# Gate scratch regrouped by chunk pairs: store layout, reload path and gating multiply of the expert phase

A Trainium2 kernel in raw Bass, reviewed for correctness before it was run.

## The reference

~~~python
import math
import jax, jax.numpy as jnp
from jax import lax
import numpy as np
D_MODEL = 1024
BATCH = 1
SEQ = 512
DEPTH = 1
DEC_BATCH = 8
DEC_SEQ = 4
PAST_LEN = 4096
PAGE_SIZE = 128
N_HEADS_A = 4
D_A = D_MODEL
HEAD_DIM = D_A // N_HEADS_A
CHUNK = 64
D_B = D_MODEL
CONV_WIDTH = 3
N_KEYS = 128
N_EXPERTS = N_KEYS * N_KEYS
N_RHEADS = 8
D_KEY = 256
D_HALF = D_KEY // 2
TOPK = 16
TOKEN_BLOCK = 128
EPS = 1e-6
IN_COLS = 4 * D_A + 2 * N_HEADS_A + 3 * D_B + 2 * D_MODEL
kernel_name = "hybrid_mlstm_shortconv_peer_step"
def _split_points():
    sizes = (D_A, D_A, D_A, D_A, N_HEADS_A, N_HEADS_A, D_B, D_B, D_B, D_MODEL, D_MODEL)
    return tuple(np.cumsum(sizes)[:-1].tolist())
def rmsnorm(x, g):
    x32 = x.astype(jnp.float32)
    y = x32 * lax.rsqrt(jnp.mean(x32 * x32, axis=-1, keepdims=True) + EPS)
    return (y * g.astype(jnp.float32)).astype(x.dtype)
def mlstm_chunkwise(q, k, v, i_pre, logf, c0, n0, m0):
    b, s, h, d = q.shape
    L = math.gcd(s, CHUNK)
    nc = s // L
    def chunks_vec(t):
        return t.astype(jnp.float32).reshape(b, nc, L, h, d).transpose(1, 0, 3, 2, 4)
    def chunks_gate(t):
        return t.reshape(b, nc, L, h).transpose(1, 0, 3, 2)
    causal = jnp.tril(jnp.ones((L, L), dtype=bool))
    def step(carry, xs):
        c, n, m = carry
        qc, kc, vc, ic, fc = xs
        bcum = jnp.cumsum(fc, axis=-1)
        dmat = bcum[..., :, None] - bcum[..., None, :] + ic[..., None, :]
        dmat = jnp.where(causal, dmat, -jnp.inf)
        inter = bcum + m[..., None]
        m_row = jnp.maximum(inter, jnp.max(dmat, axis=-1))
        w = jnp.exp(dmat - m_row[..., None])
        a = jnp.exp(inter - m_row)
        sw = jnp.einsum('bhtd,bhsd->bhts', qc, kc) * w
        num = a[..., None] * jnp.einsum('bhvk,bhtk->bhtv', c, qc) + jnp.einsum('bhts,bhsv->bhtv', sw, vc)
        den = a * jnp.einsum('bhk,bhtk->bht', n, qc) + jnp.sum(sw, axis=-1)
        hout = num / jnp.maximum(jnp.abs(den), jnp.exp(-m_row))[..., None]
        m_new = m_row[..., -1]
        decay = jnp.exp(bcum[..., -1:] - bcum + ic - m_new[..., None])
        a_end = jnp.exp(bcum[..., -1] + m - m_new)
        c_new = a_end[..., None, None] * c + jnp.einsum('bhs,bhsv,bhsk->bhvk', decay, vc, kc)
        n_new = a_end[..., None] * n + jnp.einsum('bhs,bhsk->bhk', decay, kc)
        return (c_new, n_new, m_new), hout
    carry0 = (c0.astype(jnp.float32), n0.astype(jnp.float32), m0.astype(jnp.float32))
    xs = (chunks_vec(q), chunks_vec(k), chunks_vec(v), chunks_gate(i_pre), chunks_gate(logf))
    (c1, n1, m1), hs = lax.scan(step, carry0, xs)
    hs = hs.transpose(1, 0, 3, 2, 4).reshape(b, s, h, d)
    return hs, c1, n1, m1
def short_conv(u, buf, w):
    s = u.shape[1]
    ext = jnp.concatenate([buf.astype(u.dtype), u], axis=1)
    y = ext[:, 0:s] * w[0]
    for j in range(1, CONV_WIDTH):
        y = y + ext[:, j:j + s] * w[j]
    return y, ext[:, s:]
def hybrid_mixer(h, c0, n0, m0, buf0, w_in, b_if, head_norm, w_out_a, w_out_b, conv_w, w_o):
    bsz, s, _ = h.shape
    proj = jnp.einsum('bsd,dc->bsc', h, w_in)
    q, k, v, o, ig, fg, cb, cc, cx, ga, gb = jnp.split(proj, _split_points(), axis=-1)
    def heads(t):
        return t.reshape(bsz, s, N_HEADS_A, HEAD_DIM)
    i_pre = (ig + b_if[:N_HEADS_A]).astype(jnp.float32)
    logf = jax.nn.log_sigmoid((fg + b_if[N_HEADS_A:]).astype(jnp.float32))
    hcell, c1, n1, m1 = mlstm_chunkwise(heads(q), heads(k) * (HEAD_DIM ** -0.5), heads(v), i_pre, logf, c0, n0, m0)
    hn = hcell * lax.rsqrt(jnp.mean(hcell * hcell, axis=-1, keepdims=True) + EPS) * head_norm.astype(jnp.float32)
    ha = (jax.nn.sigmoid(heads(o).astype(jnp.float32)) * hn).astype(h.dtype).reshape(bsz, s, D_A)
    ya = jnp.einsum('bsc,cd->bsd', ha, w_out_a)
    conv_y, buf1 = short_conv(cc * cx, buf0, conv_w)
    yb = jnp.einsum('bsc,cd->bsd', cb * conv_y, w_out_b)
    merged = jax.nn.sigmoid(ga) * ya + jax.nn.sigmoid(gb) * yb
    out = jnp.einsum('bsd,de->bse', merged, w_o)
    return out, c1, n1, m1, buf1
def peer(h, w_query, keys1, keys2, expert_u, expert_v):
    shp = h.shape
    t = h.reshape(-1, D_MODEL)
    n_tok = t.shape[0]
    pad = (-n_tok) % TOKEN_BLOCK
    t = jnp.pad(t, ((0, pad), (0, 0)))
    blocks = t.reshape(-1, TOKEN_BLOCK, D_MODEL)
    def block_fn(xb):
        qb = jnp.einsum('td,dc->tc', xb, w_query).reshape(TOKEN_BLOCK, N_RHEADS, 2, D_HALF)
        s1 = jnp.einsum('thd,hkd->thk', qb[:, :, 0], keys1).astype(jnp.float32)
        s2 = jnp.einsum('thd,hkd->thk', qb[:, :, 1], keys2).astype(jnp.float32)
        v1, i1 = lax.top_k(s1, TOPK)
        v2, i2 = lax.top_k(s2, TOPK)
        cand = (v1[..., :, None] + v2[..., None, :]).reshape(TOKEN_BLOCK, N_RHEADS, TOPK * TOPK)
        cand_idx = (i1[..., :, None] * N_KEYS + i2[..., None, :]).reshape(TOKEN_BLOCK, N_RHEADS, TOPK * TOPK)
        best, pos = lax.top_k(cand, TOPK)
        idx = jnp.take_along_axis(cand_idx, pos, axis=-1)
        gate = jax.nn.softmax(best, axis=-1)
        u = expert_u[idx]
        act = jax.nn.gelu(jnp.einsum('thkd,td->thk', u, xb).astype(jnp.float32), approximate=False)
        vv = expert_v[idx]
        return jnp.einsum('thk,thkd->td', (gate * act).astype(xb.dtype), vv)
    out = lax.map(block_fn, blocks).reshape(-1, D_MODEL)[:n_tok]
    return out.reshape(shp)
def setup_inputs(seed: int = 0) -> dict:
    key = jax.random.key(seed)
    ks = jax.random.split(key, 24)
    f32 = jnp.float32
    nrm = lambda k, shp, sc: jax.random.normal(k, shp, f32) * sc
    return {
        "x_prompt": nrm(ks[0], (BATCH, SEQ, D_MODEL), 1.0),
        "x_sample": nrm(ks[1], (DEC_BATCH, DEC_SEQ, D_MODEL), 1.0),
        "state_mlstm_C": nrm(ks[2], (DEPTH, DEC_BATCH, N_HEADS_A, HEAD_DIM, HEAD_DIM), HEAD_DIM ** -0.5),
        "state_mlstm_n": nrm(ks[3], (DEPTH, DEC_BATCH, N_HEADS_A, HEAD_DIM), 0.1),
        "state_mlstm_m": nrm(ks[4], (DEPTH, DEC_BATCH, N_HEADS_A), 1.0),
        "state_conv": nrm(ks[5], (DEPTH, DEC_BATCH, CONV_WIDTH - 1, D_B), 1.0),
        "norm_mix": 1.0 + nrm(ks[6], (DEPTH, D_MODEL), 0.05),
        "w_in": nrm(ks[7], (DEPTH, D_MODEL, IN_COLS), D_MODEL ** -0.5),
        "b_if": jnp.concatenate([nrm(ks[8], (DEPTH, N_HEADS_A), 0.1),
                                 3.0 + nrm(ks[9], (DEPTH, N_HEADS_A), 0.5)], axis=-1),
        "head_norm": 1.0 + nrm(ks[10], (DEPTH, N_HEADS_A, HEAD_DIM), 0.05),
        "w_out_a": nrm(ks[11], (DEPTH, D_A, D_MODEL), D_A ** -0.5),
        "w_out_b": nrm(ks[12], (DEPTH, D_B, D_MODEL), D_B ** -0.5),
        "conv_w": nrm(ks[13], (DEPTH, CONV_WIDTH, D_B), CONV_WIDTH ** -0.5),
        "w_o": nrm(ks[14], (DEPTH, D_MODEL, D_MODEL), D_MODEL ** -0.5),
        "norm_ffn": 1.0 + nrm(ks[15], (DEPTH, D_MODEL), 0.05),
        "w_query": nrm(ks[16], (DEPTH, D_MODEL, N_RHEADS * D_KEY), D_MODEL ** -0.5),
        "sub_keys1": nrm(ks[17], (DEPTH, N_RHEADS, N_KEYS, D_HALF), D_HALF ** -0.5),
        "sub_keys2": nrm(ks[18], (DEPTH, N_RHEADS, N_KEYS, D_HALF), D_HALF ** -0.5),
        "expert_u": nrm(ks[19], (DEPTH, N_EXPERTS, D_MODEL), D_MODEL ** -0.5),
        "expert_v": nrm(ks[20], (DEPTH, N_EXPERTS, D_MODEL), N_RHEADS ** -0.5),
        "norm_final": 1.0 + nrm(ks[21], (D_MODEL,), 0.05),
    }
def reference(x_prompt, x_sample, state_mlstm_C, state_mlstm_n, state_mlstm_m, state_conv,
              norm_mix, w_in, b_if, head_norm, w_out_a, w_out_b, conv_w, w_o,
              norm_ffn, w_query, sub_keys1, sub_keys2, expert_u, expert_v, norm_final):
    xp, xs = x_prompt, x_sample
    cp_l, np_l, mp_l, bp_l = [], [], [], []
    cs_l, ns_l, ms_l, bs_l = [], [], [], []
    for l in range(DEPTH):
        mix_w = (w_in[l], b_if[l], head_norm[l], w_out_a[l], w_out_b[l], conv_w[l], w_o[l])
        hp = rmsnorm(xp, norm_mix[l])
        yp, cp, np_, mp, bp = hybrid_mixer(
            hp,
            jnp.zeros((BATCH, N_HEADS_A, HEAD_DIM, HEAD_DIM), jnp.float32),
            jnp.zeros((BATCH, N_HEADS_A, HEAD_DIM), jnp.float32),
            jnp.zeros((BATCH, N_HEADS_A), jnp.float32),
            jnp.zeros((BATCH, CONV_WIDTH - 1, D_B), hp.dtype),
            *mix_w)
        xp = xp + yp
        hs = rmsnorm(xs, norm_mix[l])
        ys, cs, ns, ms, bs = hybrid_mixer(hs, state_mlstm_C[l], state_mlstm_n[l], state_mlstm_m[l],
                                          state_conv[l], *mix_w)
        xs = xs + ys
        peer_w = (w_query[l], sub_keys1[l], sub_keys2[l], expert_u[l], expert_v[l])
        xp = xp + peer(rmsnorm(xp, norm_ffn[l]), *peer_w)
        xs = xs + peer(rmsnorm(xs, norm_ffn[l]), *peer_w)
        cp_l.append(cp.astype(state_mlstm_C.dtype)); np_l.append(np_.astype(state_mlstm_n.dtype))
        mp_l.append(mp.astype(state_mlstm_m.dtype)); bp_l.append(bp.astype(state_conv.dtype))
        cs_l.append(cs.astype(state_mlstm_C.dtype)); ns_l.append(ns.astype(state_mlstm_n.dtype))
        ms_l.append(ms.astype(state_mlstm_m.dtype)); bs_l.append(bs.astype(state_conv.dtype))
    y_prompt = rmsnorm(xp, norm_final)
    y_sample = rmsnorm(xs, norm_final)
    c_p = jnp.stack(cp_l, 0)
    n_p = jnp.stack(np_l, 0)
    m_p = jnp.stack(mp_l, 0)
    conv_p = jnp.stack(bp_l, 0)
    c_s = jnp.stack(cs_l, 0)
    n_s = jnp.stack(ns_l, 0)
    m_s = jnp.stack(ms_l, 0)
    conv_s = jnp.stack(bs_l, 0)
    return (y_prompt, y_sample, c_p, n_p, m_p, conv_p, c_s, n_s, m_s, conv_s)
_drawn_inputs = setup_inputs
def setup_inputs(seed=0):
    import zlib
    import numpy as np
    out = dict(_drawn_inputs(seed))
    spreads = {}
    factors = {}
    for name, (base, spread) in spreads.items():
        noise = np.random.default_rng([zlib.crc32(name.encode()), seed]).standard_normal(out[name].shape)
        drawn = base * np.exp(spread * noise) if base else spread * noise
        out[name] = __import__('jax').numpy.asarray(drawn.astype(out[name].dtype))
    for name, factor in factors.items():
        out[name] = (out[name] * factor).astype(out[name].dtype)
    return out
~~~

## The kernel before

This version passed the check below.

Parts that the change does not touch are left out, as marked.

~~~python
from contextlib import ExitStack
import concourse.bass as bass
from concourse import mybir
F32 = mybir.dt.float32
F32R = mybir.dt.float32r
U32 = mybir.dt.uint32
ALU = mybir.AluOpType
ACT = mybir.ActivationFunctionType
AX_X = mybir.AxisListType.X
P = 128
D = 1024
KT = D // P
SEQ = 512
NSEQ, DSEQ = 8, 4
NSAM = NSEQ * DSEQ
NTOK = SEQ + NSAM
HALF = NTOK // 2
H = 4
DH = D // H
HT = DH // P
SB = SEQ // P
NB = SB + 1
RH = 8
NKEY = 128
TOPK = 16
EPS = 1e-6
NEG = -3.0e38
CHUNKS = NKEY
RING = 4
T_Q, T_K, T_V, T_GB, T_GA, T_CONV = (KT * n for n in range(6))
T_WB, T_O, T_WA, T_WO, T_WQ = (T_CONV + KT * n for n in range(3, 8))
T_U = T_WQ + 2 * RH
T_VV = T_U + CHUNKS
T_END = T_VV + CHUNKS
AHEAD = RING - 1
ROUTE_TILES = 12
GTOK = 64
UNIT = 4
UNITS_PER_TILE = 4
STATES_PER_TILE = 2
GROUPS = SEQ // GTOK
TILES_PER_GROUP = GTOK // (UNIT * UNITS_PER_TILE)
LAST_TILES = NSAM // (UNIT * UNITS_PER_TILE)
GATE_TILES = GROUPS * TILES_PER_GROUP + LAST_TILES
PLAIN_TILES = CHUNKS - NB * ROUTE_TILES - GATE_TILES
assert PLAIN_TILES >= 2 * RING and ROUTE_TILES % RING == 0
assert NSEQ == STATES_PER_TILE * RING and H * RING == 2 * KT
DGROUPS = CHUNKS // 2
OUTS = {
    "o_y": (P, KT, NTOK), "o_cp": (H, P, HT, DH), "o_np": (P, H * HT), "o_mp": (H, 1),
    "o_convp": (P, KT, 2), "o_cs": (H * NSEQ, P, HT, DH), "o_ns": (P, H * HT, NSEQ),
    "o_ms": (H, NSEQ), "o_convs": (P, KT, NSEQ, 2),
}
def build(nc, x, wtiles, wgate, keysT, c0T, n0T, m0, conv0, vecs, bif, outs):
    ctx = ExitStack()
    with ctx:
        def sem(name):
            return ctx.enter_context(nc.semaphore(name))
        A = KT * NTOK * 4
# ... lines 60 to 81 left out
        G_MIX, G_HEAD, G_CONV, G_FFN, G_FINAL = 0, 1, 2, 5, 6
# ... lines 83 to 96 left out
        R = [R0 + k * A for k in range(8)]
        T0 = R0 + 8 * A
        TSIZE = nc.sbuf_usable_end - T0
        L0 = R[7] + 2 * D * 4
        def act_buf(name, k, dt=F32):
            return put(name, [P, KT, 2, HALF], dt, R[k])
        def flat(t):
            return t[:, :, :, :].rearrange("p k a b -> p k (a b)")
        X = act_buf("x_in", 0)
        H_hi, H_lo = act_buf("h_hi", 1, F32R), act_buf("h_lo", 2, F32R)
        Q, K = act_buf("q", 3), act_buf("k", 4)
        VT = act_buf("v_feature", 0)
        HN = act_buf("hn", 0)
# ... lines 110 to 115 left out
        SG = put("sg", [P, 2 * KT, 2, HALF], F32, R[5])
# ... lines 117 to 121 left out
        sq_ffn, sq_final = act_buf("sq_ffn", 3), act_buf("sq_final", 1)
        sq = [put(f"sq{n}", [P, 2, HALF], F32, T0 + n * 2176) for n in range(2)]
        rs = put("rs", [P, 2, HALF], F32, T0 + 2 * 2176)
        ht = [put(f"ht{n}", [P, 2, HALF], F32, T0 + (3 + n) * 2176) for n in range(2)]
        wg_raw = put("wg_raw", [P, KT, P], F32, T0 + 5 * 2176)
        wg_hi = put("wg_hi", [P, KT, P], F32R, R[3])
        wg_lo = put("wg_lo", [P, KT, P], F32R, R[3] + 4096)
        GB = R[5]
        grow = [put(f"grow{n}", [64, NTOK], F32, GB + n * 2176) for n in range(12)]
        M_row = put("m_stab", [H, NTOK], F32, T0)
        E_row = put("e_row", [H, NTOK], F32, T0 + 2176)
        W = [put(f"w_sc{n}", [P, SB * SEQ - P * (SB * (SB - 1) // 2)], F32, T0 + 4352 + n * 5120)
             for n in range(2)]
# ... lines 135 to 138 left out
        STR = 4
# ... lines 140 to 152 left out
        al_row = put("al_row", [H, NSAM], F32, T0 + 4352 + 10240)
        tmp = [put(f"tmp{n}", [P, 2, HALF], F32, T0 + n * 2176) for n in range(2)]
        cc_t = put("cc_t", [P, 2, HALF], F32, T0 + 2 * 2176)
        so_t = [put(f"so_t{n}", [P, 2, HALF], F32, T0 + (2 + n) * 2176) for n in range(2)]
        u_t = put("u_t", [P, 2, HALF], F32, T0 + 3 * 2176)
        y_t = put("y_t", [P, 2, HALF], F32, T0 + 4 * 2176)
        ext = put("ext", [P, NSEQ, 2 + DSEQ], F32, T0 + 5 * 2176)
        qT = [put(f"qT{n}", [P, 2, HALF], F32, T0 + n * 2176) for n in range(2)]
        keys_sb = put("keys_sb", [P, 2 * RH, NKEY], F32, R[6])
        S_all = put("s_all", [P, NB, 2 * RH, NKEY], F32, R[3])
        o = R[3] + NB * 2 * RH * NKEY * 4
        S_blk = put("s_blk", [P, 2 * RH, NKEY], F32, o)
        cand = put("cand", [P, RH, TOPK, TOPK], F32, o + 8192)
        eq = put("eq", [P, RH, TOPK, TOPK], F32, o + 2 * 8192)
        pr = put("pr", [P, RH, TOPK, TOPK], F32, o + 3 * 8192)
        assert o + 4 * 8192 <= R[3] + 77824
        A_ring = [put(f"a_ring{n}", [P, 2, HALF], F32, T0 + n * 2176) for n in range(4)]
        t1 = T0 + 4 * 2176
        small = {}
        for name, shape, dt in (
            ("val", [P, 2 * RH, TOPK], F32), ("ind", [P, 2 * RH, TOPK], U32), ("indf", [P, 2 * RH, TOPK], F32),
            ("best", [P, RH, TOPK], F32), ("pos", [P, RH, TOPK], U32), ("posw", [P, RH, TOPK], U32),
            ("posf", [P, RH, TOPK], F32), ("e1", [P, RH, TOPK], F32), ("e2", [P, RH, TOPK], F32),
            ("gate", [P, RH, TOPK], F32), ("zsum", [P, RH], F32),
        ):
            small[name] = put(name, shape, dt, t1)
            t1 += shape[1] * (shape[2] if len(shape) > 2 else 1) * 4
        assert t1 <= nc.sbuf_usable_end
        G_st = [put(f"g_st{n}", [P, NKEY, GTOK], F32, R[3] + n * 32768) for n in range(2)]
        oh = R[3] + 65536
        O2 = [put(f"o2_{n}", [P, UNIT, NKEY], F32, oh + n * 4096) for n in range(2)]
        A1 = [put(f"a1_{n}", [P, UNIT, NKEY], F32, oh + n * 4096 + 2048) for n in range(2)]
        ch = R[3] + 77824
        i1T = put("i1T", [P, NTOK], F32, ch)
        i2T = put("i2T", [P, NTOK], F32, ch + 2176)
        gT = put("gT", [P, NTOK], F32, ch + 2 * 2176)
        assert ch + 3 * 2176 <= R[3] + 5 * A
        PA = [put(f"pa{n}", [P, 2, HALF], F32, R[3] + n * 2176) for n in range(4)]
        PG = [put(f"pg{n}", [P, 2, HALF], F32, R[3] + (4 + n) * 2176) for n in range(4)]
        P_hi = [put(f"p_hi{n}", [P, 2, HALF], F32R, R[4] + n * 2176) for n in range(4)]
        P_lo = [put(f"p_lo{n}", [P, 2, HALF], F32R, R[4] + (4 + n) * 2176) for n in range(4)]
        assert TSIZE >= 15 * 1024, TSIZE
        A_dram = nc.dram_tensor("a_scratch", (CHUNKS, P, NTOK), F32).ap()
        G_dram = nc.dram_tensor("g_scratch", (CHUNKS, P, NTOK), F32).ap()
        pair = [ctx.enter_context(nc.psum_tensor(f"pair{n}", [P, 1024], F32)) for n in range(4)]
        pv = [t[:, :].rearrange("p (a b) -> p a b", a=2)[:, :, 0:HALF] for t in pair]
        def bank(n):
            return pair[n // 2][:, 512 * (n % 2):512 * (n % 2) + 512]
        x_in = [sem(f"x_loaded{k}") for k in range(KT)]
        consts_in = sem("consts_loaded")
        wg_in = sem("gate_weights_loaded")
        raw_in = [sem(f"raw_loaded{r}") for r in range(RING)]
        hi_made = sem("weights_hi_made")
        lo_made = sem("weights_lo_made")
        tile_done = sem("tile_done")
        out_used = sem("out_used")
        masks_step, masks_made = sem("masks_step"), sem("masks_made")
        sq_made, sq_used, ssq_done, std_made = sem("sq_made"), sem("sq_used"), sem("ssq_done"), sem("std_made")
        ht_made, hh_made, hl_made = sem("ht_made"), sem("hh_made"), sem("hl_made")
        wg_hi_made, wg_lo_made, gate_done = sem("wg_hi_made"), sem("wg_lo_made"), sem("gate_done")
        gate_act = sem("gate_act")
        gate_neg = sem("gate_neg")
        rows_made = sem("rows_made")
        row_args = sem("row_args")
        dve_chain = sem("dve_chain")
# ... lines 218 to 225 left out
        cout_made, cout_stored, n_used = sem("cout_made"), sem("cout_stored"), sem("n_used")
        sam_zero = sem("sam_zero")
        sb_done, sam_al, sam_arg, sam_exp, sam_sw = (sem("sam_bcast_done"), sem("sam_alpha"), sem("sam_arg"),
                                                     sem("sam_exp"), sem("sam_sw"))
        c0_in = [sem(f"c0_in{n}") for n in range(STR)]
        upd_done, cn_made = sem("upd_done"), sem("cn_made")
        cn_stored = [sem(f"cn_stored{n}") for n in range(STR)]
        km_made, sam_num = sem("km_made"), sem("sam_num")
        sam_abs, sam_hout, sam_sq, sam_rms, sam_std, sam_hn = (sem("sam_abs"), sem("sam_hout"), sem("sam_sq"),
                                                               sem("sam_rms"), sem("sam_std"), sem("sam_hn"))
        t_made, t_hi, t_lo = sem("t_made"), sem("t_hi"), sem("t_lo")
        cc_used = sem("cc_used")
        xa_in = sem("x_again_loaded")
        keys_in = sem("keys_loaded")
        sc_done, sc_used = sem("scores_done"), sem("scores_used")
        blk_made, blk_used = sem("block_copied"), sem("block_used")
        sm_arg, sm_exp, choice_made = sem("softmax_arg"), sem("softmax_exp"), sem("choice_made")
        ct_done, ct_used = sem("choice_turned"), sem("choice_kept")
        onehot_made, g_done, g_used = sem("onehot_made"), sem("gate_units_done"), sem("gate_units_used")
        g_stored = [sem(f"g_stored{n}") for n in range(2)]
        a_stored = [sem(f"a_stored{n}") for n in range(4)]
        ag_in = [sem(f"ag_in{n}") for n in range(4)]
        p_made, p_hi_made, p_lo_made = sem("p_made"), sem("p_hi_made"), sem("p_lo_made")
        down_done, y_used = sem("down_done"), sem("y_used")
        y_made, stored = sem("y_made"), sem("stored")
        block = ctx.enter_context(nc.Block())
        @block.sync
        def _(sp):
            for k in range(KT):
                sp.dma_start(flat(X)[:, k, :], x[:, k, :]).then_inc(x_in[k], 16)
            for dst, src in ((vec[:, :, :], vecs), (bias_if[:, :], bif), (m0_sb[:, :], m0),
                             (conv0_sb[:, :, :, :], conv0), (n0_sb[:, :, :], n0T)):
                sp.dma_start(dst, src).then_inc(consts_in, 16)
            sp.dma_start(wg_raw[:, :, :], wgate).then_inc(wg_in, 16)
            def load_tile(group, r):
                sp.dma_start(w_raw[r][:, :, :], wtiles[group * RING + r]).then_inc(raw_in[r], 16)
            def load_tiles(first, last):
                with sp.Fori(first, last) as i:
                    for r in range(RING):
                        sp.wait_ge(lo_made, i * RING + (r - RING + 1))
                        load_tile(i, r)
            for r in range(RING):
                load_tile(0, r)
# ... lines 269 to 274 left out
            def states(i, last):
                for r in range(RING):
                    sp.wait_ge(lo_made, i * RING + (T_GB + r + 1))
                    load_tile(i + (T_GB // RING + 1), r)
                    for u in range(STATES_PER_TILE * r, STATES_PER_TILE * (r + 1)):
                        sp.wait_ge(cn_made, i * NSEQ + (u + 3))
                        sp.dma_start(outs["o_cs"][i * NSEQ + u], cn_ring[u % STR][:, :, :]).then_inc(cn_stored[u % STR], 16)
                        if not last or u + STR < NSEQ:
                            load_c0(i, u + STR)
            for u in range(STR):
                load_c0(0, u)
            with sp.Fori(0, H - 1) as i:
                states(i, False)
            states(H - 1, True)
            load_tiles((T_CONV + RING) // RING, (T_WA + RING) // RING)
            sp.wait_ge(out_used, T_WA + 2)
            sp.dma_start(flat(X_again), x).then_inc(xa_in, 16)
            load_tiles((T_WA + RING) // RING, (T_WO + RING) // RING)
            sp.wait_ge(t_lo, KT * 3)
            sp.dma_start(keys_sb[:, :, :], keysT).then_inc(keys_in, 16)
            load_tiles((T_WO + RING) // RING, T_VV // RING - 1)
            def load_ag(c, s):
                sp.dma_start(PA[s][:, :, :].rearrange("p a b -> p (a b)"), A_dram[c]).then_inc(ag_in[s], 16)
                sp.dma_start(PG[s][:, :, :].rearrange("p a b -> p (a b)"), G_dram[c]).then_inc(ag_in[s], 16)
            for n in range(2):
                sp.wait_ge(g_stored[n], 16 * (GROUPS // 2 + (1 - n)))
            for s in range(4):
                sp.wait_ge(a_stored[s], 16)
                load_ag(s, s)
            load_tiles(T_VV // RING - 1, (T_VV + RING) // RING)
            for n in range(4):
                sp.wait_ge(a_stored[n], 16 * (CHUNKS // 4))
            with sp.Fori(1, CHUNKS // 4) as i:
                for s in range(4):
                    sp.wait_ge(lo_made, i * RING + (T_VV + s - RING + 1))
                    sp.dma_start(w_raw[s][:, :, :], wtiles[i * RING + (T_VV + s)]).then_inc(raw_in[s], 16)
                    sp.wait_ge(p_lo_made, i * 4 + (s - 3))
                    load_ag(i * 4 + s, s)
            n_out = 0
            for name, src, ready, count in (
                ("o_np", np_sb[:, :], n_used, H), ("o_mp", mp_sb[:, :], rows_made, 1),
                ("o_ms", ms_sb[:, :], rows_made, 1), ("o_ns", ns_sb[:, :, :], sam_hn, 1),
                ("o_convp", convp_sb[:, :, :], t_lo, KT), ("o_convs", convs_sb[:, :, :, :], t_lo, KT),
            ):
                sp.wait_ge(ready, count)
                sp.dma_start(outs[name], src).then_inc(stored, 16)
                n_out += 1
            for k in range(KT):
                sp.wait_ge(y_made, k + 1)
                sp.dma_start(outs["o_y"][:, k, :], X2[:, k, :, :].rearrange("p a b -> p (a b)")).then_inc(stored, 16)
                n_out += 1
            sp.wait_ge(stored, 16 * n_out)
            for n in range(STR):
                sp.wait_ge(cn_stored[n], 16 + 16 * (H * NSEQ // STR))
            sp.wait_ge(cout_stored, 16 * H)
        @block.gpsimd
        def _(pool):
            pool.memset(ones[:, :], 1.0).then_inc(masks_step, 1)
            pool.memset(ident[:, :], 0.0).then_inc(masks_step, 1)
# ... lines 334 to 337 left out
            pool.memset(eps_col[:, :], EPS).then_inc(masks_step, 1)
            pool.iota(iota[:, :], [[1, NKEY]], base=0, channel_multiplier=0,
                      allow_small_or_imprecise_dtypes=True).then_inc(masks_step, 1)
            pool.iota(iota16[:, :], [[1, TOPK]], base=0, channel_multiplier=0,
# ... lines 342 to 364 left out
        def _(pe):
            def project(i, t, hi, lo, before=None, after=None):
# ... lines 367 to 369 left out
                for k in range(KT):
                    if before is not None:
                        before(k)
                    for w, xs in ((w_hi, (hi, lo)), (w_lo, (hi,))):
                        for x_part in xs:
                            for a in range(2):
                                mm = nc.tensor.matmul(out[:, 512 * a:512 * a + HALF], w[r][:, k, :],
                                                      x_part[:, k, a, :], start=(k == 0 and w is w_hi and x_part is hi),
                                                      stop=(k == KT - 1 and w is w_lo))
# ... lines 379 to 389 left out
            def sum_squares(base, out, part):
                for k in range(KT):
                    pe.wait_ge(sq_made, base + k + 1)
                    for a in range(2):
                        mm = nc.tensor.matmul(out[:, 512 * a:512 * a + HALF], ones[:, :], part(k)[:, a, :],
                                              start=(k == 0), stop=(k == KT - 1))
                    mm.then_inc(sq_used, 1)
# ... lines 397 to 399 left out
            for k in range(KT):
                pe.wait_ge(hl_made, k + 1)
                for w, xs in ((wg_hi, (H_hi, H_lo)), (wg_lo, (H_hi,))):
                    for x_part in xs:
                        for a in range(2):
                            mm = nc.tensor.matmul(pair[1][:, 512 * a:512 * a + HALF], w[:, k, :], x_part[:, k, a, :],
                                                  start=(k == 0 and w is wg_hi and x_part is H_hi),
                                                  stop=(k == KT - 1 and w is wg_lo))
# ... lines 408 to 492 left out
            for h in range(H):
                nc.tensor.matmul(bank(0)[0:NSAM, P + h * NSAM:P + (h + 1) * NSAM], sel[0:H, h, 0:NSAM],
                                 M_row[:, SEQ:NTOK], start=True, stop=True)
                nc.tensor.matmul(bank(1)[:, h * NSAM:(h + 1) * NSAM], sel[0:H, h, :], al_row[:, :], start=True, stop=True)
                nc.tensor.matmul(bank(4)[:, 2 * P + h * NSAM:2 * P + (h + 1) * NSAM], sel[0:H, h, :], E_row[:, SEQ:NTOK],
                                 start=True, stop=True)
            for h in range(H):
                for k in range(HT):
                    mm = nc.tensor.matmul(bank(0)[0:NSAM, h * NSAM:(h + 1) * NSAM], flat(K)[:, h * HT + k, SEQ:NTOK],
                                          flat(Q)[:, h * HT + k, SEQ:NTOK], start=(k == 0), stop=(k == HT - 1))
            mm.then_inc(sb_done, 1)
            pe.wait_ge(sam_sw, 1)
# ... lines 505 to 521 left out
            def state_unit(i, u):
                pe.wait_ge(c0_in[u % STR], i * (16 * (NSEQ // STR)) + 16 * (u // STR + 1))
                q_flat = q_al[:, :, :].rearrange("p f t -> p (f t)")
                for v in range(HT):
                    for k in range(HT):
                        mm = nc.tensor.matmul(bank(5)[:, bass.ds(i * (HT * NSAM) + (v * NSAM + u * DSEQ), DSEQ)],
                                              c0_ring[u % STR][:, k, v * P:(v + 1) * P],
                                              q_flat[:, bass.ds(i * (HT * NSAM) + (k * NSAM + u * DSEQ), DSEQ)],
                                              start=False, stop=(k == HT - 1), skip_group_check=True)
                mm.then_inc(sam_num, 1)
                pe.wait_ge(km_made, i * NSEQ + (u + 1))
                pe.wait_ge(cn_made, i * NSEQ + (u + 1))
                for k in range(HT):
                    mm = nc.tensor.matmul(bank(6 + u % 2)[:, k * DH:(k + 1) * DH], km[u % 2][:, k * P:(k + 1) * P],
                                          v_sam[:, bass.ds(i * DH, DH)], start=True, stop=True)
                mm.then_inc(upd_done, 1)
            with pe.Fori(0, H) as i:
# ... lines 539 to 597 left out
            def gate_unit(i, per, u):
                pe.wait_ge(onehot_made, i * per + (u + 1))
                pe.wait_ge(g_used, i * per + (u + 1))
                for q in range(UNIT):
                    mm = nc.tensor.matmul(bank(4 + u % 4)[:, q * NKEY:(q + 1) * NKEY], O2[u % 2][:, q, :],
                                          A1[u % 2][:, q, :], start=True, stop=True)
                mm.then_inc(g_done, 1)
            t0 = T_U + NB * ROUTE_TILES
            def up_and_gate(i, r):
                def after(k):
                    u, rest = divmod(k + 1, KT // UNITS_PER_TILE)
                    if rest == 0:
                        gate_unit(i, RING * UNITS_PER_TILE, UNITS_PER_TILE * r + u - 1)
                project(i, t0 + r, H_hi, H_lo, after=after)
            with pe.Fori(0, GATE_TILES // RING) as i:
# ... lines 613 to 620 left out
            def down(i, g):
                pe.wait_ge(lo_made, i * RING + (T_VV + 2 * g + 2))
                pe.wait_ge(p_lo_made, i * RING + (2 * g + 2))
                for d in range(KT):
# ... lines 625 to 627 left out
                    for c in range(2):
                        r = (2 * g + c) % RING
                        for w, xs in ((w_hi, (P_hi, P_lo)), (w_lo, (P_hi,))):
                            for x_part in xs:
                                for a in range(2):
                                    mm = nc.tensor.matmul(out[:, 512 * a:512 * a + HALF], w[r][:, d, :],
                                                          x_part[r][:, a, :],
                                                          start=(c == 0 and w is w_hi and x_part is P_hi),
                                                          stop=(c == 1 and w is w_lo))
                    mm.then_inc(down_done, 1)
            pe.wait_ge(out_used, T_VV + 2)
            pe.wait_ge(g_used, NTOK // UNIT + 4)
            with pe.Fori(0, DGROUPS // 2) as i:
                for g in range(2):
# ... lines 642 to 645 left out
        def _(act):
# ... lines 647 to 754 left out
            act.wait_ge(sam_hout, 1)
            nc.scalar.activation(sqs[:, :, :], flat(HN)[:, :, SEQ:NTOK], ACT.Square).then_inc(sam_sq, 1)
            act.wait_ge(sam_rms, 1)
            nc.scalar.activation(rss[:, :, :], bank(4)[:, 3 * P:4 * P].rearrange("p (h t) -> p h t", h=H), ACT.Sqrt,
# ... lines 759 to 797 left out
            def expert_act(i, t, c, s, beside=None):
# ... lines 799 to 805 left out
                act.wait_ge(out_used, i * RING + (t + 3))
                act.dma_start(A_dram[c], A_ring[s][:, :, :].rearrange("p a b -> p (a b)")).then_inc(a_stored[s], 16)
            def route_block(b, n):
                if not isinstance(b, int) or b > 0:
# ... lines 810 to 821 left out
            route_block(SB, NSAM)
            def keep_unit(i, per, u, st, col):
                act.wait_ge(g_done, i * per + (u + 3))
                nc.scalar.activation(st[:, :, col:col + UNIT],
                                     bank(4 + u % 4).rearrange("p (q k) -> p k q", q=UNIT),
                                     ACT.Copy).then_inc(g_used, 1)
            act.sem_inc(g_used, 4)
            t0 = T_U + NB * ROUTE_TILES
            upg = TILES_PER_GROUP * UNITS_PER_TILE
            TPG = TILES_PER_GROUP
            def gate_group(i, n, wait_stored):
                if wait_stored:
                    act.wait_ge(g_stored[n], i * 16)
                for r in range(TPG):
                    t = t0 + n * TPG + r
                    def keep(units):
                        for u in units:
                            keep_unit(i, 2 * upg, n * upg + UNITS_PER_TILE * r + u, G_st[n],
                                      UNIT * (UNITS_PER_TILE * r + u))
                    expert_act(i * (2 * TPG // RING), t, i * (2 * TPG) + (t - T_U), (t - T_U) % 4,
                               lambda: keep(range(UNITS_PER_TILE - 1)))
                    keep((UNITS_PER_TILE - 1,))
                act.wait_ge(g_used, i * (2 * upg) + ((n + 1) * upg + 4))
                act.dma_start(G_dram[:, :, bass.ds(i * (2 * GTOK) + n * GTOK, GTOK)].rearrange("c p t -> p c t"),
                              G_st[n][:, :, :]).then_inc(g_stored[n], 16)
            for n in range(2):
                gate_group(0, n, False)
            with act.Fori(1, GROUPS // 2) as i:
                for n in range(2):
                    gate_group(i, n, True)
            act.wait_ge(g_stored[0], 16 * (GROUPS // 2))
            t0 += GROUPS * TPG
            for r in range(LAST_TILES):
                t = t0 + r
                expert_act(0, t, t - T_U, (t - T_U) % 4)
                for u in range(UNITS_PER_TILE):
                    keep_unit(0, 0, GROUPS * upg + UNITS_PER_TILE * r + u, G_st[0], UNIT * (UNITS_PER_TILE * r + u))
            act.wait_ge(g_used, GROUPS * upg + LAST_TILES * UNITS_PER_TILE + 4)
            act.dma_start(G_dram[:, :, SEQ:NTOK].rearrange("c p t -> p c t"),
                          G_st[0][:, :, 0:NSAM]).then_inc(g_stored[0], 16)
            t0 += LAST_TILES
            for t in range(t0, t0 + PLAIN_TILES % RING):
                expert_act(0, t, t - T_U, (t - T_U) % 4)
            t0 += PLAIN_TILES % RING
            with act.Fori(0, PLAIN_TILES // RING - 1) as i:
                for r in range(RING):
                    expert_act(i, t0 + r, i * RING + (t0 + r - T_U), (t0 + r - T_U) % 4)
            for c in range(2):
                act.wait_ge(p_made, c + 1)
                nc.scalar.activation(P_hi[c][:, :, :], PA[c][:, :, :], ACT.Copy).then_inc(p_hi_made, 1)
            for t in range(T_VV - RING, T_VV):
                expert_act(0, t, t - T_U, (t - T_U) % 4)
            weights_hi(0, T_VV + AHEAD)
            def down_group(i, g, weights):
                for c in (2 * g + 2, 2 * g + 3):
                    if not isinstance(i, int) or g > 0:
                        act.wait_ge(down_done, i * 2 * KT + KT * g)
                    act.wait_ge(p_made, i * RING + (c + 1))
                    nc.scalar.activation(P_hi[c % 4][:, :, :], PA[c % 4][:, :, :], ACT.Copy).then_inc(p_hi_made, 1)
                if weights:
                    for c in (2 * g, 2 * g + 1):
# ... lines 883 to 894 left out
        def _(dve):
# ... lines 896 to 932 left out
            F = slice(32, 32 + H)
            HS = slice(0, H)
# ... lines 935 to 953 left out
            def sam(t, j):
                return t[HS, SEQ:NTOK].rearrange("p (b j) -> p b j", j=DSEQ)[:, :, j]
            link(nc.vector.tensor_copy(sam(bcum, 0), sam(logf, 0)))
            for j in range(1, DSEQ):
# ... lines 958 to 968 left out
            nc.vector.tensor_scalar(grow[7][HS, 0:SEQ], a_row[HS, 0:SEQ], M_row[:, SEQ - 1:SEQ], None, ALU.subtract)
            seqs = lambda t: t[HS, SEQ:NTOK].rearrange("p (b j) -> p b j", j=DSEQ)
            nc.vector.tensor_tensor(seqs(grow[7]), seqs(a_row),
                                    sam(M_row, DSEQ - 1).unsqueeze(2).broadcast_to([H, NSEQ, DSEQ]),
# ... lines 973 to 1027 left out
            for h in range(H):
# ... lines 1029 to 1049 left out
                ins.then_inc(head_done, 1)
            def heads(ap):
                return ap.rearrange("p (h t) -> p h t", h=H)
            dve.wait_ge(sb_done, 1)
            link(nc.vector.memset(dm[:, :, :], 0.0))
# ... lines 1055 to 1060 left out
            link(nc.vector.tensor_tensor(
                q_al[:, :, :].rearrange("p (h k) t -> p h k t", k=HT),
                flat(Q)[:, :, SEQ:NTOK].rearrange("p (h k) t -> p h k t", k=HT),
                alpha_s[:, :, :].unsqueeze(2).broadcast_to([P, H, HT, NSAM]), ALU.mult))
            nc.vector.tensor_tensor(qn[:, :, :].rearrange("p f (b j) -> p f b j", j=DSEQ),
# ... lines 1066 to 1071 left out
            with dve.Fori(0, H) as i:
                for u in range(NSEQ):
                    dve.wait_ge(upd_done, i * NSEQ + (u + 1))
                    nc.vector.tensor_scalar(km[u % 2][:, :], k_sam[:, bass.ds(i * DH, DH)],
                                            dm[:, :, :].rearrange("p h b -> p (h b)")[:, bass.ds(i * NSEQ + u, 1)],
                                            None, ALU.mult).then_inc(km_made, 1)
                    dve.wait_ge(upd_done, i * NSEQ + (u + 3))
                    dve.wait_ge(c0_in[u % STR], i * (16 * (NSEQ // STR)) + 16 * (u // STR + 1))
                    dve.wait_ge(cn_stored[u % STR], i * (16 * (NSEQ // STR)) + 16 * (u // STR + 1))
                    nc.vector.scalar_tensor_tensor(
                        out=cn_ring[u % STR][:, :, :].rearrange("p k v -> p (k v)"),
                        in0=c0_ring[u % STR][:, :, :].rearrange("p k v -> p (k v)"),
                        scalar=alpha_s[:, :, :].rearrange("p h t -> p (h t)")
                        [:, bass.ds(i * NSAM + (u * DSEQ + DSEQ - 1), 1)],
                        in1=bank(6 + u % 2), op0=ALU.mult, op1=ALU.add).then_inc(cn_made, 1)
            a_end = alpha_s[:, :, :].rearrange("p h (b j) -> p h b j", j=DSEQ)[:, :, :, DSEQ - 1]
# ... lines 1088 to 1094 left out
            link(nc.vector.reciprocal(rsam[:, :, :], rsam[:, :, :]))
            hs = flat(HN)[:, :, SEQ:NTOK]
            hs4 = hs.rearrange("p (h k) t -> p h k t", k=HT)
            nc.vector.tensor_tensor(hs4, bank(5)[:, 0:2 * P].rearrange("p (h k t) -> p h k t", h=H, k=HT),
# ... lines 1099 to 1116 left out
            with dve.Fori(0, 2) as i:
                for m in range(4):
# ... lines 1119 to 1130 left out
                    dve.sem_inc(cc_used, 1)
                    wc = [vec[:, G_CONV + q, bass.ds(j, 1)] for q in range(3)]
                    clink(nc.vector.tensor_scalar(y_t[:, :, :], u_t[:, :, :], wc[2], None, ALU.mult))
                    for q, lag in ((1, 1), (0, 2)):
# ... lines 1135 to 1137 left out
                    clink(nc.vector.tensor_copy(ext[:, :, 2:2 + DSEQ],
                                                uf[:, SEQ:NTOK].rearrange("p (b j) -> p b j", j=DSEQ)))
                    ys = yf[:, SEQ:NTOK].rearrange("p (b j) -> p b j", j=DSEQ)
                    for q in (1, 0):
                        clink(nc.vector.scalar_tensor_tensor(out=ys, in0=ext[:, :, q:q + DSEQ], scalar=wc[q], in1=ys,
# ... lines 1143 to 1174 left out
            with dve.Fori(0, 2 * RH // RING) as i:
                for r in range(RING):
                    dve.wait_ge(sc_done, i * RING + (r + 3))
                    j = i * RING + r
                    nc.vector.tensor_copy(S_all[:, 0:SB, j, :],
                                          pair[2 + r % 2][:, 0:SB * P].rearrange("p (b k) -> p b k", k=NKEY))
                    nc.vector.tensor_copy(S_all[0:NSAM, SB, j, :],
                                          pair[2 + r % 2][0:NSAM, SB * P:NB * P]).then_inc(sc_used, 1)
            def route(b, n):
# ... lines 1184 to 1232 left out
                t = slice(0, n)
                cols = bass.ds(b * P, n)
                nc.vector.tensor_copy(i1T[:, cols], bank(4)[:, 0:n])
                nc.vector.tensor_copy(i2T[:, cols], bank(4)[:, P:P + n])
                nc.vector.tensor_copy(gT[:, cols], bank(4)[:, 2 * P:2 * P + n]).then_inc(ct_used, 1)
            for b in range(NB):
                route(b, P if b < SB else NSAM)
            dve.wait_ge(ct_used, NB)
            PER = 4
            base = links[0]
            block4 = [P, UNIT, NKEY]
            with dve.Fori(0, NTOK // UNIT // PER) as i:
                for u in range(PER):
                    t = bass.ds(i * (PER * UNIT) + u * UNIT, UNIT)
                    dve.wait_ge(g_done, i * PER + (u + 1))
                    nc.vector.tensor_tensor(A1[u % 2][:, :, :], iota[:, :].unsqueeze(1).broadcast_to(block4),
                                            i1T[:, t].unsqueeze(2).broadcast_to(block4),
                                            ALU.is_equal).then_inc(dve_chain, 1)
                    nc.vector.tensor_tensor(O2[u % 2][:, :, :], iota[:, :].unsqueeze(1).broadcast_to(block4),
                                            i2T[:, t].unsqueeze(2).broadcast_to(block4), ALU.is_equal)
                    dve.wait_ge(dve_chain, i * PER + (base + u + 1))
                    nc.vector.tensor_tensor(A1[u % 2][:, :, :], A1[u % 2][:, :, :],
                                            gT[:, t].unsqueeze(2).broadcast_to(block4), ALU.mult).then_inc(onehot_made, 1)
            links[0] += NTOK // UNIT
            def gated(i, c):
                s = c % 4
                dve.wait_ge(ag_in[s], i * 32 + 32 * (c // 4 + 1))
                nc.vector.tensor_tensor(PA[s][:, :, :], PA[s][:, :, :], PG[s][:, :, :], ALU.mult).then_inc(p_made, 1)
            def gated_lo(i, c):
                s = c % 4
                dve.wait_ge(p_hi_made, i * RING + (c + 1))
                nc.vector.tensor_tensor(P_lo[s][:, :, :], PA[s][:, :, :], P_hi[s][:, :, :].bitcast(F32),
                                        ALU.subtract).then_inc(p_lo_made, 1)
            def add(i, g, d):
                dve.wait_ge(down_done, i * 2 * KT + (KT * g + d + 1))
                dve.wait_ge(y_used, i * 2 * KT + (KT * g + d + 1))
                nc.vector.tensor_tensor(X2[:, d, :, :], pv[d % 4], X2[:, d, :, :], ALU.add).then_inc(y_used, 1)
            def group(i, g, more):
                if more:
                    gated(i, 2 * g + 2)
                    gated(i, 2 * g + 3)
                for d in range(KT):
                    if d == 2 and more:
                        gated_lo(i, 2 * g + 2)
                        gated_lo(i, 2 * g + 3)
                    add(i, g, d)
            for c in range(2):
                gated(0, c)
            for c in range(2):
# ... lines 1282 to 1288 left out
def kernel(**inputs):
# ... lines 1290 to 1301 left out
    stream = np.concatenate([
        tiles(q), tiles(k), tiles(v), tiles(gb), tiles(ga), conv, tiles(a["w_out_b"][0]), tiles(o),
        tiles(a["w_out_a"][0]), tiles(a["w_o"][0]), tiles(a["w_query"][0]), tiles(a["expert_u"][0].T),
        a["expert_v"][0].reshape(CHUNKS, P, KT, P)])
    wgate = np.zeros((D, P), np.float32)
    wgate[:, 0:H] = ig
# ... lines 1308 to 1311 left out
    x = np.concatenate([a["x_prompt"].reshape(SEQ, D), a["x_sample"].reshape(NSAM, D)])
    keys = np.stack([a["sub_keys1"][0], a["sub_keys2"][0]], axis=1).reshape(2 * RH, NKEY, P)
    arrays = {
        "x": x.reshape(NTOK, KT, P).transpose(2, 1, 0),
        "wtiles": stream,
        "wgate": tiles(wgate)[0],
# ... lines 1318 to 1328 left out
    ins = [nc.dram_tensor(f"in_{n}", t.shape, mybir.dt.from_np(t.dtype), kind="ExternalInput").ap()
           for n, t in arrays.items()]
    outs = {n: nc.dram_tensor(n, s, F32, kind="ExternalOutput").ap() for n, s in OUTS.items()}
    build(nc, *ins, outs)
    r = run_bass_kernel_spmd(nc, [{f"in_{n}": t for n, t in arrays.items()}], core_ids=[0]).results[0]
    y = r["o_y"].transpose(2, 1, 0).reshape(NTOK, D)
    return (
        y[:SEQ].reshape(1, SEQ, D), y[SEQ:].reshape(NSEQ, DSEQ, D),
# ... lines 1337 to 1346 left out
~~~

## The change

The gate matrix is now kept in DRAM by pairs of chunks, so each 64-token store writes runs of 512 bytes and each reload fetches the gates of two chunks in one DMA. The 32 sample tokens get a dense staging tile of their own, `G_sam`, so their store is contiguous in SBUF too. On the way back the activations and the gates load on separate semaphores, `pa_in` and `pg_in`. The vector engine multiplies each chunk in two pieces, samples and prompt, picking its half of the pair out of `PG`.

~~~diff
--- before.py
+++ after.py
@@ -178,8 +178,9 @@
             small[name] = put(name, shape, dt, t1)
             t1 += shape[1] * (shape[2] if len(shape) > 2 else 1) * 4
         assert t1 <= nc.sbuf_usable_end
         G_st = [put(f"g_st{n}", [P, NKEY, GTOK], F32, R[3] + n * 32768) for n in range(2)]
+        G_sam = put("g_sam", [P, NKEY, NSAM], F32, R[3])
         oh = R[3] + 65536
         O2 = [put(f"o2_{n}", [P, UNIT, NKEY], F32, oh + n * 4096) for n in range(2)]
         A1 = [put(f"a1_{n}", [P, UNIT, NKEY], F32, oh + n * 4096 + 2048) for n in range(2)]
         ch = R[3] + 77824
@@ -187,14 +188,14 @@
         i2T = put("i2T", [P, NTOK], F32, ch + 2176)
         gT = put("gT", [P, NTOK], F32, ch + 2 * 2176)
         assert ch + 3 * 2176 <= R[3] + 5 * A
         PA = [put(f"pa{n}", [P, 2, HALF], F32, R[3] + n * 2176) for n in range(4)]
-        PG = [put(f"pg{n}", [P, 2, HALF], F32, R[3] + (4 + n) * 2176) for n in range(4)]
+        PG = [put(f"pg{n}", [P, 2 * NTOK], F32, R[3] + (4 + 2 * n) * 2176) for n in range(2)]
         P_hi = [put(f"p_hi{n}", [P, 2, HALF], F32R, R[4] + n * 2176) for n in range(4)]
         P_lo = [put(f"p_lo{n}", [P, 2, HALF], F32R, R[4] + (4 + n) * 2176) for n in range(4)]
         assert TSIZE >= 15 * 1024, TSIZE
         A_dram = nc.dram_tensor("a_scratch", (CHUNKS, P, NTOK), F32).ap()
-        G_dram = nc.dram_tensor("g_scratch", (CHUNKS, P, NTOK), F32).ap()
+        G_dram = nc.dram_tensor("g_scratch", (CHUNKS // 2, P, 2 * NTOK), F32).ap()
         pair = [ctx.enter_context(nc.psum_tensor(f"pair{n}", [P, 1024], F32)) for n in range(4)]
         pv = [t[:, :].rearrange("p (a b) -> p a b", a=2)[:, :, 0:HALF] for t in pair]
         def bank(n):
             return pair[n // 2][:, 512 * (n % 2):512 * (n % 2) + 512]
@@ -243,9 +244,10 @@
         ct_done, ct_used = sem("choice_turned"), sem("choice_kept")
         onehot_made, g_done, g_used = sem("onehot_made"), sem("gate_units_done"), sem("gate_units_used")
         g_stored = [sem(f"g_stored{n}") for n in range(2)]
         a_stored = [sem(f"a_stored{n}") for n in range(4)]
-        ag_in = [sem(f"ag_in{n}") for n in range(4)]
+        pa_in = [sem(f"pa_in{n}") for n in range(4)]
+        pg_in = [sem(f"pg_in{n}") for n in range(2)]
         p_made, p_hi_made, p_lo_made = sem("p_made"), sem("p_hi_made"), sem("p_lo_made")
         down_done, y_used = sem("down_done"), sem("y_used")
         y_made, stored = sem("y_made"), sem("stored")
         block = ctx.enter_context(nc.Block())
@@ -292,25 +294,30 @@
             load_tiles((T_WA + RING) // RING, (T_WO + RING) // RING)
             sp.wait_ge(t_lo, KT * 3)
             sp.dma_start(keys_sb[:, :, :], keysT).then_inc(keys_in, 16)
             load_tiles((T_WO + RING) // RING, T_VV // RING - 1)
-            def load_ag(c, s):
-                sp.dma_start(PA[s][:, :, :].rearrange("p a b -> p (a b)"), A_dram[c]).then_inc(ag_in[s], 16)
-                sp.dma_start(PG[s][:, :, :].rearrange("p a b -> p (a b)"), G_dram[c]).then_inc(ag_in[s], 16)
+            def load_act(c, s):
+                sp.dma_start(PA[s][:, :, :].rearrange("p a b -> p (a b)"), A_dram[c]).then_inc(pa_in[s], 16)
+            def load_gates(pair_of_chunks, s):
+                sp.dma_start(PG[s][:, :], G_dram[pair_of_chunks]).then_inc(pg_in[s], 16)
             for n in range(2):
                 sp.wait_ge(g_stored[n], 16 * (GROUPS // 2 + (1 - n)))
             for s in range(4):
                 sp.wait_ge(a_stored[s], 16)
-                load_ag(s, s)
+                load_act(s, s)
+            for s in range(2):
+                load_gates(s, s)
             load_tiles(T_VV // RING - 1, (T_VV + RING) // RING)
             for n in range(4):
                 sp.wait_ge(a_stored[n], 16 * (CHUNKS // 4))
             with sp.Fori(1, CHUNKS // 4) as i:
                 for s in range(4):
                     sp.wait_ge(lo_made, i * RING + (T_VV + s - RING + 1))
                     sp.dma_start(w_raw[s][:, :, :], wtiles[i * RING + (T_VV + s)]).then_inc(raw_in[s], 16)
                     sp.wait_ge(p_lo_made, i * 4 + (s - 3))
-                    load_ag(i * 4 + s, s)
+                    load_act(i * 4 + s, s)
+                    if s % 2:
+                        load_gates(i * 2 + s // 2, s // 2)
             n_out = 0
             for name, src, ready, count in (
                 ("o_np", np_sb[:, :], n_used, H), ("o_mp", mp_sb[:, :], rows_made, 1),
                 ("o_ms", ms_sb[:, :], rows_made, 1), ("o_ns", ns_sb[:, :, :], sam_hn, 1),
@@ -841,10 +848,10 @@
                     expert_act(i * (2 * TPG // RING), t, i * (2 * TPG) + (t - T_U), (t - T_U) % 4,
                                lambda: keep(range(UNITS_PER_TILE - 1)))
                     keep((UNITS_PER_TILE - 1,))
                 act.wait_ge(g_used, i * (2 * upg) + ((n + 1) * upg + 4))
-                act.dma_start(G_dram[:, :, bass.ds(i * (2 * GTOK) + n * GTOK, GTOK)].rearrange("c p t -> p c t"),
-                              G_st[n][:, :, :]).then_inc(g_stored[n], 16)
+                act.dma_start(G_dram[:, :, bass.ds(i * (4 * GTOK) + n * (2 * GTOK), 2 * GTOK)].rearrange("c p x -> p c x"),
+                              G_st[n][:, :, :].rearrange("p (c s) t -> p c (s t)", s=2)).then_inc(g_stored[n], 16)
             for n in range(2):
                 gate_group(0, n, False)
             with act.Fori(1, GROUPS // 2) as i:
                 for n in range(2):
@@ -854,12 +861,12 @@
             for r in range(LAST_TILES):
                 t = t0 + r
                 expert_act(0, t, t - T_U, (t - T_U) % 4)
                 for u in range(UNITS_PER_TILE):
-                    keep_unit(0, 0, GROUPS * upg + UNITS_PER_TILE * r + u, G_st[0], UNIT * (UNITS_PER_TILE * r + u))
+                    keep_unit(0, 0, GROUPS * upg + UNITS_PER_TILE * r + u, G_sam, UNIT * (UNITS_PER_TILE * r + u))
             act.wait_ge(g_used, GROUPS * upg + LAST_TILES * UNITS_PER_TILE + 4)
-            act.dma_start(G_dram[:, :, SEQ:NTOK].rearrange("c p t -> p c t"),
-                          G_st[0][:, :, 0:NSAM]).then_inc(g_stored[0], 16)
+            act.dma_start(G_dram[:, :, 2 * SEQ:2 * NTOK].rearrange("c p x -> p c x"),
+                          G_sam[:, :, :].rearrange("p (c s) t -> p c (s t)", s=2)).then_inc(g_stored[0], 16)
             t0 += LAST_TILES
             for t in range(t0, t0 + PLAIN_TILES % RING):
                 expert_act(0, t, t - T_U, (t - T_U) % 4)
             t0 += PLAIN_TILES % RING
@@ -1255,10 +1262,16 @@
                                             gT[:, t].unsqueeze(2).broadcast_to(block4), ALU.mult).then_inc(onehot_made, 1)
             links[0] += NTOK // UNIT
             def gated(i, c):
                 s = c % 4
-                dve.wait_ge(ag_in[s], i * 32 + 32 * (c // 4 + 1))
-                nc.vector.tensor_tensor(PA[s][:, :, :], PA[s][:, :, :], PG[s][:, :, :], ALU.mult).then_inc(p_made, 1)
+                dve.wait_ge(pa_in[s], i * 16 + 16 * (c // 4 + 1))
+                dve.wait_ge(pg_in[s // 2], i * 16 + 16 * (c // 4 + 1))
+                pa = PA[s][:, :, :].rearrange("p a b -> p (a b)")
+                prompt = pa[:, 0:SEQ].rearrange("p (g t) -> p g t", t=GTOK)
+                gates = PG[s // 2][:, 0:2 * SEQ].rearrange("p (g s t) -> p g s t", s=2, t=GTOK)[:, :, s % 2, :]
+                samples = PG[s // 2][:, 2 * SEQ + (s % 2) * NSAM:2 * SEQ + (s % 2 + 1) * NSAM]
+                nc.vector.tensor_tensor(pa[:, SEQ:NTOK], pa[:, SEQ:NTOK], samples, ALU.mult)
+                nc.vector.tensor_tensor(prompt, prompt, gates, ALU.mult).then_inc(p_made, 1)
             def gated_lo(i, c):
                 s = c % 4
                 dve.wait_ge(p_hi_made, i * RING + (c + 1))
                 nc.vector.tensor_tensor(P_lo[s][:, :, :], PA[s][:, :, :], P_hi[s][:, :, :].bitcast(F32),
~~~

## The check

The check is the build for the chip, then a run in the instruction-level simulator with its race detector on. The run must end, and the outputs must be finite and agree with the reference within bounds. The ways it can end:

A. it passes
B. a data race: two accesses to the same memory (SBUF, PSUM or DRAM) that nothing orders, a PSUM bank conflict among them
C. a semaphore race: a wait that different increments can meet, or an increment or clear that is not ordered with a wait and can change what the wait sees
D. deadlock or hang: instructions wait on each other for ever, whether the build finds the cycle, the simulator stops, or the run times out
E. NaN or inf turns up in an output or on the way
F. wrong values: finite, but they differ from the reference by more than the check allows
G. a read of memory that was never written or still holds another tile's data, or an access out of bounds
H. the build refuses the kernel: no space, an operand or instruction that the hardware rules do not allow, or a check of the builder such as low-precision accumulation
I. the chip stops the program with an error

## The review, before the run

**Layout.** The prompt store writes at `i * (4 * GTOK) + n * (2 * GTOK)`. With group g = 2i + n, that is column 128·g. Inside a run, `"p (c s) t -> p c (s t)"` puts chunk 2c+s, token t at s·64 + t. The reader splits `PG[:, 0:1024]` as (g s t) with s=2, t=64 and takes `s % 2`, which is the same formula. Both sides of the multiply are [128, 8, 64].

Samples are stored at columns 1024..1087 as s·32 + t. They are read at `2 * SEQ + (s % 2) * NSAM`, which matches. The slot `s // 2` with s = c % 4 agrees with pair index (4i+c)//2 taken modulo 2.

**Coverage.** Eight groups of 128 columns plus 64 give 1088 = 2·NTOK, so no scratch column stays unwritten. `G_sam` is filled in columns 0..31 by 2 tiles × 4 units × 4 tokens. The largest pair index is 31·2+1 = 63, inside the 64 rows.

**Space.** `PG[n]` is 4352 bytes at offsets 8704 and 13056 from `R[3]`. It ends at 17408 = A, exactly where `P_hi` begins at `R[4]`, so the four old gate tiles' bytes are reused. `G_sam` takes 16384 bytes inside `G_st[0]`.

**`G_sam` over `G_st[0]`.** The writer is ScalarE. The earlier stores that read these bytes are closed by the kept line `act.wait_ge(g_stored[0], 16 * (GROUPS // 2))`. The sample store follows the `g_used` wait. SP then waits for `g_stored[0]` ≥ 80 and `g_stored[1]` ≥ 64 before any `PA` or `PG` load, so both the DRAM reads and the SBUF reuse are ordered.

**Semaphore counts.** `pa_in[s]` gets one 16 before the loop and one per trip. Chunk 4i+c is load number i + c//4 of its slot, so `i * 16 + 16 * (c // 4 + 1)` is exact. `pg_in[h]` gets the same count, one load per trip at s=1 or s=3, and the same wait is exact for both chunks of a pair. A slot's next load is issued only after the previous one was waited for, so increments of different loads cannot mix.

**Reuse of `PG`.** This deserves the least trust, because two chunks now share one buffer. `PG[0]` is reloaded at s=1 behind `p_lo_made >= 4i-2`, the residual of chunk 4(i-1)+1. That is the odd chunk, the last reader. `PG[1]` is reloaded at s=3 behind 4i, the residual of chunk 4(i-1)+3. VectorE increments `p_lo_made` after both multiplies in its own order. A load at even s would have been too early, but `if s % 2` excludes it.

**Deadlock.** An even chunk's gates now arrive one SP step later. Chunk 4j needs the residual of 4j-3 and lo tile T_VV+4j-3. VectorE has already issued residuals up to 4j-1 in the preceding group. ScalarE has made hi weights past that tile: for j = 1 since it preloads through `T_VV + AHEAD`, and for later j likely in `down_group`. Chunk 4j-2 needs residual 4j-5 and lo tile T_VV+4j-5, both older. SP gains no new wait, and the residuals and lo tiles that the later load stands behind come before VectorE needs its gates, so no cycle appears. At the start, `load_gates` follows only old stores.

**Two multiplies, one increment.** The sample multiply carries no increment; the prompt multiply after it raises `p_made`. The passing version relied on the same in-order completion: the `O2` write before `onehot_made`, and the paired `S_all` copies before `sc_used`. The two pieces are disjoint and together cover 0..543. `p_made` still rises once per chunk, so ScalarE's waits keep their meaning.

**Build.** All operands start at partition 0, and the patterns have at most three dimensions. The merge (s t) is contiguous because s steps 64 over a 64-long t. Two extra semaphores come out of the 256 on the core, of which some are reserved. Residual doubt lies in `rearrange` splitting and merging in one call.

**Numerics.** The same products are formed, only in another order of storage.

Chances: A 90%, B 3%, C 1%, D 1%, E 0.5%, F 1.5%, G 1%, H 1.5%, I 0.5%.

Forecast: A

## The result

The version passed the check.

## Why

The run ended with finite outputs within the bounds, and the race detector raised nothing. No earlier try of this change is shown, so the explanation comes from the code.

**The layout closes.** Group g = 2i + n is stored at `i * (4 * GTOK) + n * (2 * GTOK)`, which is column 128·g. `"p (c s) t -> p c (s t)"` puts token t of half s at s·64 + t within that run. The reader splits `PG[s // 2][:, 0:2 * SEQ]` with `"p (g s t) -> p g s t"` and takes `s % 2`, the same formula. Eight groups give 1024 columns and the samples 64 more, so all 1088 are written. Had the reader used the order (s g t), every shape would still have fitted and the prompt values would have been wrong (not run).

**The samples get a dense tile.** In `G_st[0][:, :, 0:NSAM]` the halves lie 64 elements apart while t runs over 32, so (s t) is not one even step there. `G_sam`, with rows of 32, makes the merge contiguous. It lies on the bytes of `G_st[0]`, and the kept line `act.wait_ge(g_stored[0], 16 * (GROUPS // 2))` makes ScalarE wait for all four earlier stores before it writes there.

**DRAM is written before it is read.** SP waits for 80 on `g_stored[0]` (four group stores and the sample store) and 64 on `g_stored[1]` before any `PA` or `PG` load. The same waits free the staging bytes that `PA` and `PG` reuse.

**The counts match.** Chunk 4i + c is load number i + c//4 + 1 of its slot in `PA`, and its pair is load number i + c//4 + 1 of its slot in `PG`. Both waits ask for `i * 16 + 16 * (c // 4 + 1)`. `load_gates` runs once per pair because of `if s % 2`; without that guard each slot would get two increments per trip and the waits could be met by the wrong load (not run). Keeping the old factor of 32 would have asked for increments that never come (not run).

**`PG` is free when reloaded.** `PG[0]` is loaded at s = 1 after `p_lo_made` reaches 4i − 2, which counts the residual of chunk 4(i−1) + 1. `PG[1]` is loaded at s = 3 after 4i. VectorE issues both multiplies of a pair before either of its residuals in `group`, so the readers are behind it.

**SP does not block itself.** The gates of chunk 4j come at s = 1 of trip j, behind residual 4j − 3. Before VectorE multiplies chunk 4j it has issued residuals through 4j − 1 in the preceding group. The wait on `lo_made` depends on weight code that is left out above; the run's end shows that it is met.

**One increment covers two multiplies.** The sample multiply has none, and `.then_inc(p_made, 1)` sits on the later prompt multiply. This needs VectorE to finish in issue order, as the earlier version did with `O2` before `onehot_made`. With the increment on the first piece, ScalarE could copy prompt columns not yet multiplied (not run).

What is not settled: the actual error margin, and any gain in time.

## On a chip

No chip run is shown. The simulator accepts `p_made` on the second multiply as covering the first; the Trainium skill's VectorE page measures stale same-engine reads when no semaphore stands between two consecutive instructions, but does not measure this case, where another engine reads after a later instruction's increment. Whether the longer runs of the store save time is also open, since nothing shown timed them.

## The review in hindsight

The forecast of A was right, and it came from numbers. The deciding step was the reuse of `PG`: it matched the loads at s = 1 and s = 3 to `p_lo_made` counts of 4i − 2 and 4i, and found the last reader of each pair behind them. The layout formula, the 80 and 64 on `g_stored`, and the exact counts on `pa_in` and `pg_in` closed the rest.

One sentence is wrong: "A load at even s would have been too early, but `if s % 2` excludes it." It assumed that the odd chunk's multiply may come after the even chunk's residual. In `group`, `gated(i, 2 * g + 2)` and `gated(i, 2 * g + 3)` both stand before the first `gated_lo`, and VectorE works in order. The even chunk's residual therefore already lies behind both reads of the pair. The guard is still needed so that each pair is loaded once, because a load on every s would double the increments on `pg_in`. The slip did not touch the forecast.

The deadlock paragraph takes the progress of `lo_made` partly on trust, since the code that raises it is left out above.

## What to carry to other kernels

When two work items come to share one buffer, find the last reader in the engine's issue order and check that the reload waits for a count raised once that reader has finished; then recount the increments per slot and trip against every wait. When a scratch layout changes, write the store address and the load address as formulas in the same indices and compare them, and check that the pieces cover every column. A merge of two dimensions needs a source whose outer step equals the inner step times the inner count, so a narrow slice of a wide tile may need a dense tile of its own, placed behind the wait that frees the old bytes.
